# A change to a kernel

A Trainium2 kernel in Tile. Each change is traced through the code before it is run; then its result is given, and at the end why.

## The inputs

From the reference program:

~~~python
D_MODEL = 1024
BATCH = 1
SEQ = 1024
DEPTH = 1
GRID_W = 64
CTX_LEN = 256
D_HY = D_MODEL // 4
D_HG = D_MODEL // 2
D_FN = D_MODEL // 4
D_MIX = D_HY + D_HG + D_FN
HY_ORDER = 2
HY_SHORT_CONV = 3
HY_BANDS = 16
HY_EMB_DIM = 1 + 2 * HY_BANDS
HY_FILTER_HIDDEN = 64
HY_DECAY_TARGET = 1e-2
HY_FAST_DECAY_PCT = 0.3
HY_SLOW_DECAY_PCT = 1.5
D_HY_PROJ = (HY_ORDER + 1) * D_HY
HG_HEAD_DIM = 128
HG_HEADS = D_HG // HG_HEAD_DIM
HG_CHUNK = 64
HG_PROJ = 5 * D_HG
FN_GROUPS = 4
FN_GROUP_DIM = D_FN // FN_GROUPS
D_PROJ = D_HY_PROJ + HG_PROJ + D_FN
N_EXPERTS = 16
N_GROUPS = 4
EXPERTS_PER_GROUP = N_EXPERTS // N_GROUPS
TOP_K = 2
D_EXPERT = 512
N_MOD = 6
RMS_EPS = 1e-6
POS_BASE = 10000.0
kernel_name = "hybrid_hyena_hgrn2_fnet_moe_dit"
~~~

The reference program's inputs, by name, type and shape:

~~~text
x: float32 [1, 1024, 1024]
c: float32 [1, 1024]
ctx: float32 [1, 256, 1024]
c_ctx: float32 [1024]
ada_w: float32 [1, 1024, 6144]
ada_b: float32 [1, 6144]
norm1_g: float32 [1, 1024]
norm2_g: float32 [1, 1024]
w_in: float32 [1, 1024, 3584]
w_out: float32 [1, 1024, 1024]
hy_conv_w: float32 [1, 3, 768]
hy_conv_b: float32 [1, 768]
hy_filt_w1: float32 [1, 33, 64]
hy_filt_b1: float32 [1, 64]
hy_filt_w2: float32 [1, 64, 64]
hy_filt_b2: float32 [1, 64]
hy_filt_w3: float32 [1, 64, 1024]
hy_filt_freq: float32 [1, 64]
hy_bias: float32 [1, 2, 256]
hy_norm_g: float32 [1, 256]
hg_lower_bounds: float32 [1, 2, 512]
hg_norm_g: float32 [1, 512]
fn_w: float32 [1, 4, 64, 64]
fn_b: float32 [1, 256]
fn_norm_g: float32 [1, 256]
router_w: float32 [1024, 16]
router_b: float32 [16]
moe_w_gate: float32 [1, 16, 1024, 512]
moe_w_up: float32 [1, 16, 1024, 512]
moe_w_down: float32 [1, 16, 512, 1024]
final_norm_g: float32 [1024]
~~~

## The kernel

This version passes the check below. Parts that the changes do not touch are left out, as marked.

~~~python
import math
from contextlib import ExitStack
import numpy as np
import concourse.bass as bass
import concourse.tile as tile
from concourse import mybir
F32 = mybir.dt.float32
F32R = mybir.dt.float32r
I32 = mybir.dt.int32
U32 = mybir.dt.uint32
BF = mybir.dt.bfloat16
U8 = mybir.dt.uint8
AF = mybir.ActivationFunctionType
OP = mybir.AluOpType
PS = bass.MemoryType.PSUM
DR = bass.MemoryType.DRAM
P = 128
D = 1024
KD = D // P
H = P // 2
L = 1024
NT = L // P
LC = 256
EPS = 1e-6
NE = 16
# ... lines 26 to 42 left out
def shape_constants():
    c = {}
    f32 = np.float32
    quarter = D // 4
# ... lines 47 to 57 left out
    ev, od = np.arange(0, 512, 2), np.arange(1, 512, 2)
    mev = 1024 - ev
    mev[0] = 512
    order = np.concatenate([ev, od, mev, 1024 - od])
    t = np.linspace(0, 1, L, dtype=f32)
    w = (f32(2.0 * math.pi) * np.arange(L, dtype=f32) / f32(L)).astype(f32)
    bands = np.linspace(1e-4, 15, 16, dtype=f32)
    bw = (bands[:, None] * w[None]).astype(f32).astype(np.float64)
    z = np.concatenate([t[None].astype(np.float64), np.cos(bw), -np.sin(bw)], 0).astype(f32)
    c["zt"] = np.ascontiguousarray(z[:, order])
    dl = np.linspace(math.log(1e-2) / 1.5, math.log(1e-2) / 0.3, 256).astype(f32)
    dec = np.exp(-(t[:, None].astype(np.float64) * np.abs(dl)[None].astype(np.float64))).astype(f32)
    c["dec"] = np.ascontiguousarray(dec[order].reshape(8, P, 256))
    g = np.arange(512)
    def th(n):
        return np.pi * np.asarray(n, np.float64)[:, None] * (2 * g + 0.5)[None] / 1024
    te, to = th(ev), th(od)
    tabs = [np.cos(te) + np.sin(te), np.cos(te) - np.sin(te), np.cos(to) + np.sin(to), np.cos(to) - np.sin(to)]
    fw = np.stack([x.reshape(2, P, 4, P) for x in tabs])
    fw = fw.transpose(3, 2, 0, 1, 4).reshape(4, P, 8 * P)
    c["fwh"], c["fwl"] = hilo(fw)
    alt = math.sqrt(2.0) * (-1.0) ** g
    iv = np.zeros((4, P, 4 * 258))
    for i, x in enumerate(tabs):
        x = np.concatenate([x.T, alt[:, None], 0 * alt[:, None]], 1) if i == 0 else x.T
        n = x.shape[1]
        iv[i, :, : 4 * n] = x.reshape(4, P, n).transpose(1, 0, 2).reshape(P, 4 * n)
    c["ivh"], c["ivl"] = hilo(iv)
    c["alt"] = np.tile(((-1.0) ** np.arange(P)).astype(f32)[None], (1, 4))
    jj = np.arange(64)
    a64 = 2 * np.pi * (np.outer(jj, jj) % 64) / 64
    c["dft64"] = np.concatenate([np.cos(a64), np.sin(a64)], 1).astype(f32) / f32(256)
    l = np.arange(258)
    tb = []
    for n in (ev, od):
        a = 2 * np.pi * (np.outer(n, l) % 1024) / 1024
        tb += [np.cos(a), np.sin(a)]
    tb = np.stack(tb).reshape(4, 2, P, 258).transpose(2, 0, 1, 3).reshape(P, 8 * 258)
    c["fnh"], c["fnl"] = hilo(tb)
    c["alt2"] = ((-1.0) ** l).astype(f32)[None]
    s, t = np.arange(32)[:, None], np.arange(32)[None]
    lv = []
    for h in (4, 2, 1):
        lv.append((s // (2 * h) == t // (2 * h)) & (s // h != t // h))
    lv.append(s == t)
    lv.append(s // 16 == t // 16)
    c["lvm"] = np.ascontiguousarray(np.tile(np.stack(lv, 1), (4, 1, 1)).astype(f32))
    return c
MAGIC = 12582912.0
TWO_PI_HI = 6.28125
LATER = (10, 14), (22,)
POOL_Q = ()
POOL_K = (64, 32, 16, 8, 4, 2, 1)
TWO_PI_LO = 2.0 * math.pi - 6.28125
def halves(x):
    return [x[:, :512], x[:, 512:]]
def begun(task):
    first = next(task)
    def rest():
        yield first
        yield from task
    return rest()
SEQ = [x for h in range(4) for x in (("k", h, 10 + h), ("k", h, 14 + h), ("q", h, 6 + h), ("g", h, 22 + h))]
def next_proj(ct=None):
    cts = [x[2] for x in SEQ]
# ... lines 123 to 129 stand in the diff
N2POOL = (1,3,5,7)
class Weave:
    def __init__(self, tc):
        self.tc = tc
        self.clock = dict(pe=0.0, dve=0.0, act=0.0, pool=0.0, dma=0.0)
        self.done = {}
        self.ends = {}
    def load(self, name, us, at=0.0):
        c = self.clock
        c["dma"] = max(c["dma"], at) + us
        self.ends[name] = c["dma"] + 2.0
    def start(self, t):
        kind, *x = t[2]
        if kind == "need":
            return -1.0 if x[0] in self.done else None
        if kind == "pe":
            return max(t[1], self.clock["pe"])
        if kind == "v":
            return max([t[1]] + [self.clock[e] for e, us in x[0].items() if us])
        return t[1] if kind == "bg" else -1.0
    def step(self, t, s, live):
        kind, *x = t[2]
        c = self.clock
        if kind == "pe":
            t[1] = c["pe"] = s + x[0]
        elif kind in ("v", "bg"):
            end = []
            for e, us in x[0].items():
                if us:
                    c[e] = max(c[e], t[1]) + us
                    end.append(c[e])
            end = max(end, default=t[1]) + LAT * len(end)
            if kind == "v":
                t[1] = end
            elif x[1]:
                self.ends[x[1]] = end + x[2]
        elif kind == "load":
            self.load(x[0], x[1], t[1])
        elif kind == "wait":
            t[1] = max(t[1], self.ends[x[0]])
        elif kind == "set":
            self.done[x[0]] = t[1]
        elif kind == "need":
            t[1] = max(t[1], self.done[x[0]])
        elif kind == "call":
            x[0]()
        else:
            assert kind == "spawn"
            self.n += 1
            self.begin(x[0], t[1], live, x[1] if len(x) > 1 else self.n, t[4])
    def more(self, task, lead):
        if not lead:
            return next(task, None)
        with self.tc.high_priority(offset=lead):
            return next(task, None)
    def begin(self, task, at, live, rank, lead):
        r = self.more(task, lead)
        if r is not None:
            live.append([task, at, r, rank, lead])
    def run(self, *tasks, lead=()):
        live = []
        at = max(self.clock[e] for e in ("pe", "dve", "act"))
        for self.n, g in enumerate(tasks):
            self.begin(g, at, live, self.n, lead[self.n] if lead else 0)
        while live:
            s, _, t = min((s, t[3], t) for t in live if (s := self.start(t)) is not None)
            self.step(t, s, live)
            t[2] = self.more(t[0], t[4])
            if t[2] is None:
# ... lines 199 to 205 left out
class Kern:
# ... lines 207 to 215 left out
    def split(self, hi, lo, src, eng="act", leng="dve"):
        nc = self.nc
        if eng == "act":
            nc.scalar.activation(hi, src, AF.Copy)
# ... lines 220 to 249 left out
    def filters(self):
        tc = self.tc
        with tc.tile_pool(name="flo", bufs=1, side="right") as p:
            hh = p.tile([P, 512], F32R, name="hh")
            hl = p.tile([P, 512], F32R, name="hl")
            sdh = p.tile([P, 2, 512], F32R, name="sdh")
            sdl = p.tile([P, 2, 512], F32R, name="sdl")
            with tc.tile_pool(name="mlp", bufs=1, side="right") as q:
                yield from self.filter_mlp(q, hh, hl, sdh, sdl)
            with tc.tile_pool(name="flt", bufs=1, side="right") as q:
                for o in range(2):
                    yield from self.filter_spectra(q, o, hh, hl, sdh, sdl)
    def filter_mlp(self, p, hh, hl, sdh, sdl):
# ... lines 263 to 270 left out
        sides = [slice(0, H), slice(H, P)]
# ... lines 272 to 277 left out
        for i in range(2):
# ... lines 279 to 295 left out
            nc.scalar.activation(a, ps, AF.Identity, scale=fp[:, 0:1], bias=fb[:, i : i + 1])
# ... lines 297 to 305 left out
        self.split(hh, hl, h)
    def filter_spectra(self, p, o, hh, hl, sdh, sdl):
# ... lines 308 to 314 left out
        for c in range(4):
            ge, decs = [], []
            for i in (c, c + 4):
                dec = p.tile([P, 256], F32, name="dec", bufs=4)
                nc.scalar.dma_start(dec, io["dec"][i])
                decs.append(dec)
            yield T(0.65)
            pair = [self.bank() for r in range(2)]
            cs = slice(c * P, c * P + P)
            for i, (l, r) in enumerate(((hh, sdh), (hh, sdl), (hl, sdh))):
                for f in range(2):
                    k = slice(f * H, f * H + H)
                    nc.tensor.matmul(pair[f], l[k, cs], r[k, o], start=i == 0, stop=i == 2)
            yield B(1.2)
            for ps, dec in zip(pair, decs):
# ... lines 330 to 333 left out
                ge.append(g)
# ... lines 335 to 354 left out
        for b in range(4):
            th, tl = self.conv_table("fw", b, behind=self.aws[1 + b][3][:, 0, :1] if o == 0 and b < 2 else None)
            half = []
            for par in range(2):
# ... lines 359 to 371 left out
                half.append(ps)
            yield B(1.2, 0.5)
            e = p.tile([P, 512], F32, tag="fev", name="fev", bufs=1)
            nc.scalar.activation(e, half[0], AF.Copy)
# ... lines 376 to 381 left out
    def conv_table(self, kind, b, at=None, behind=None):
# ... lines 383 to 385 left out
        for i, s in enumerate("hl"):
# ... lines 387 to 390 left out
            out.append(t.rearrange("p (i f) -> p i f", i=8 if kind == "fw" else 4))
# ... lines 392 to 401 left out
    def ada_block(self, j):
        nc, io = self.nc, self.io
        ps = self.bank(name="adaps")
        for i in range(4):
# ... lines 406 to 408 left out
            else:
                n = 4 * j + i
                for m in range(max(n, self.ada_next), min(n + self.ada_bufs, 48)):
# ... lines 412 to 414 left out
                    self.awq.append(t)
# ... lines 416 to 425 left out
        nc.scalar.activation(s, ps, AF.Copy)
# ... lines 427 to 469 left out
        vec = self.nc.vector
# ... lines 471 to 490 left out
    def x_load(self, t):
        xt = self.nrm.tile([P, D], F32, name="xt", bufs=8)
        self.nc.sync.dma_start(xt, self.io["x"][t * P : t * P + P])
        self.weave.load(f"x{t}", 1.46)
        self.xts.append(xt)
    def norm1_load(self, src, g0, gn, which):
# ... lines 497 to 499 left out
        for i in range(gn):
# ... lines 501 to 506 left out
            else:
                xt = p.tile([P, D], F32, name="xt", bufs=2)
# ... lines 509 to 518 left out
            junk = p.tile([P, D], BF, name="junk", bufs=1)
            nc.scalar.activation(junk, xt, AF.Square, accum_out=ss[:, i : i + 1])
            xs.append(xt)
        yield V(1.0, 0.5)
        r = self.rstd(p, ss[:, :gn], D, "n1")
        return xs, r
    def norm1_out(self, xs, r, g0, gn, hi, lo, which):
# ... lines 526 to 530 left out
        for k in range(KD):
# ... lines 532 to 537 left out
            nc.scalar.activation(
                v, ps, AF.Identity, scale=self.scale1[:, k, which : which + 1], bias=self.shift[:, k, which : which + 1]
            )
            dst = slice(g0 * P, g0 * P + w)
# ... lines 542 to 545 left out
    def norm1(self, src, n, tiles, which):
        groups = []
        for g0 in range(0, n // P, 4):
            gn = min(4, n // P - g0)
            xs, r = yield from self.norm1_load(src, g0, gn, which)
            groups.append((xs, r, g0, gn))
# ... lines 552 to 568 left out
    def proj(self, ct, after=None, leng="dve"):
# ... lines 570 to 576 left out
        for f in range(2):
            ps = self.pbank(name="zps")
            ts = slice(f * 512, f * 512 + 512)
# ... lines 580 to 582 left out
            out.append(ps)
# ... lines 584 to 587 left out
    def hyena_in(self, ct, after, pool, tag, leng="dve"):
# ... lines 589 to 593 left out
        for f in range(2):
            nc.scalar.activation(out[:, f * 512 : f * 512 + 512], z[f], AF.Identity, scale=w1, bias=self.pcol("cb", ct))
# ... lines 596 to 611 left out
    def conv_fwd(self, o, u, p, gh, gl):
# ... lines 613 to 618 left out
        for ch in range(2):
            fold.append(self.fold(p, u[ch]))
# ... lines 621 to 625 left out
        r5 = p.tile([1, 256], F32, tag="be", name="r5", bufs=2)
# ... lines 627 to 641 left out
        for b in range(4):
# ... lines 643 to 646 left out
            for par in range(2):
                ps = self.bank(name="fwps")
                for i in range(2):
                    yield T(0.7)
                    cs = slice(i * 256, i * 256 + 256)
# ... lines 652 to 660 left out
                half.append(ps)
            tabs.append(self.conv_table(*(("fw", b + 2) if b < 2 else ("iv", b - 2))))
            yield B(5.6, 1.5, 1.3, name="cg")
            e = p.tile([P, 512], F32, tag="t2k", name="ev", bufs=2)
            nc.scalar.activation(e, half[0], AF.Copy)
# ... lines 666 to 687 left out
    def conv_inv(self, o, gh, gl, out, p):
        nc = self.nc
        late = []
        for i in range(2):
            t = p.tile([P, 2, 1024], F32R, tag=f"d{'hl'[i]}", name="ivtab", bufs=1)
            late.append(self.conv_table("iv", 2 + i, [t[:, 0], t[:, 1]]))
        yield ("wait", "cg")
        for par in range(2):
            tabs = late if par else [self.tabs.pop(0) for i in range(2)]
            for ch in range(2):
                ps = []
                for i in range(2):
# ... lines 700 to 703 left out
                    cs = slice(ch * P, ch * P + P)
# ... lines 705 to 708 left out
                    ps.append(q)
# ... lines 710 to 712 left out
                be = p.tile([P, 256], F32, name="be", bufs=2)
                nc.scalar.activation(be, ps[1], AF.Copy)
# ... lines 715 to 722 left out
    def chan_rstd(self, pool, ys, d, tag="t4", eps=EPS):
# ... lines 724 to 726 left out
        for y in ys:
# ... lines 728 to 730 left out
            sq.append(q)
        if len(sq) == 2:
            yield V(1.2)
            for f in range(2):
                c = slice(f * 512, f * 512 + 512)
# ... lines 736 to 746 left out
        for x, eng in ((rl, nc.gpsimd), (rh, nc.vector)):
            t = pool.tile([P, NT, P], F32R, tag=tag, name="dg", bufs=self.t4)
            eng.tensor_tensor(t, self.ident[:, None, :].to_broadcast([P, NT, P]), x[:, :, None].to_broadcast([P, NT, P]), op=OP.mult)
            dg.append(t.rearrange("p c t -> p (c t)"))
# ... lines 751 to 756 left out
    def hyena(self):
# ... lines 758 to 765 left out
        for o in range(2):
# ... lines 767 to 769 left out
            for ch in range(2):
# ... lines 771 to 773 left out
                x.append(t)
# ... lines 775 to 786 left out
    def fnet_weights(self):
# ... lines 788 to 794 left out
        for ch in range(2):
            for s in range(2):
                yield T(0.3)
                ps = self.bank(P, 64, name="bdps")
                for g in range(2):
                    r = slice(64 * g, 64 * g + 64)
                    nc.tensor.matmul(ps[r], dft[:, 64 * s : 64 * s + 64], w[:, 2 * ch + g], start=True, stop=True)
                yield V(0.2)
                for g in range(2):
                    r = slice(64 * g, 64 * g + 64)
# ... lines 805 to 808 left out
    def proj_out(self, cts, after=None):
        for n, ct in enumerate(cts):
# ... lines 811 to 814 left out
            for f in range(2):
                self.nc.scalar.activation(x[:, f * 512 : f * 512 + 512], z[f], AF.Copy)
            self.nc.sync.dma_start(self.zdr[ct], x)
            yield ("set", f"z{ct}")
    def fnet(self):
# ... lines 820 to 857 left out
        for d in range(2):
            q = []
            for s in range(2):
                for par in range(2):
                    yield T(0.7)
                    ps = self.bank(P, 258, name="ldft")
                    cs = slice(s * 256 + d * P, s * 256 + d * P + P)
# ... lines 865 to 869 left out
                    if s == 0 and par == 0:
                        ds = slice(d * P, d * P + P)
                        nc.tensor.matmul(ps, u5h[:, ds], self.alt2, start=False, stop=False)
                        nc.tensor.matmul(ps, u5l[:, ds], self.alt2, start=False, stop=True)
                    q.append(ps[:, :257])
# ... lines 875 to 878 left out
            nc.scalar.activation(c, q[2], AF.Copy)
# ... lines 880 to 891 left out
            ys.append(y)
# ... lines 893 to 900 left out
    def log_forget(self, k, lf, z):
        nc = self.nc
        n = k.shape[-1] // len(z)
        for i, x in enumerate(z):
            nc.scalar.activation(k[:, i * n : i * n + n], x, AF.Tanh, scale=0.5)
        nc.scalar.activation(lf, k, AF.Abs)
        nc.scalar.activation(lf, lf, AF.Ln, scale=0.5, bias=self.half)
        nc.vector.tensor_scalar(k, k, -0.5, 0.5, op0=OP.mult, op1=OP.add)
        for i, x in enumerate(z):
            c = slice(i * n, i * n + n)
            nc.vector.scalar_tensor_tensor(lf[:, c], x, 0.0, lf[:, c], op0=OP.min, op1=OP.add)
    def value_w(self):
        nc = self.nc
        for k in range(0, KD, 2):
# ... lines 915 to 918 left out
            for i in range(2):
# ... lines 920 to 922 left out
                self.wvs.append((wh, wl))
    def values(self, hi, lo, n, out):
        for t in range(n):
            ps = self.pbank(name="vps")
            c = slice(t * P, t * P + P)
# ... lines 928 to 932 left out
            self.nc.scalar.activation(out[:, t], ps, AF.Copy)
# ... lines 934 to 937 left out
        on = p.tile([P, LC], F32, name="on")
# ... lines 939 to 974 left out
    def ctx_state(self, p, v, h, k):
# ... lines 976 to 983 left out
        nc.scalar.activation(kt, ps, AF.Copy)
# ... lines 985 to 1005 left out
    def head_in(self, heads):
        nc = self.nc
        vec = nc.vector
# ... lines 1009 to 1015 left out
        for kind, h, ct in SEQ:
# ... lines 1017 to 1025 left out
            elif not early:
# ... lines 1027 to 1031 left out
            if kind == "k":
# ... lines 1033 to 1037 left out
                else:
# ... lines 1039 to 1041 left out
                    for f in range(2):
                        nc.scalar.activation(x[:, f * 512 : f * 512 + 512], z[f], AF.Copy)
                self.nlf += 1
                yield ("spawn", self.forget(r, d, x, z, self.hgs[h % 2], f"lf{self.nlf}"))
            else:
# ... lines 1047 to 1054 left out
                for f in range(2):
                    w = slice(f * 512, f * 512 + 512)
                    nc.scalar.activation(t[:, w], z[f], AF.Tanh, scale=0.5)
                yield V(1.2)
                for f in range(2):
                    w = slice(f * 512, f * 512 + 512)
# ... lines 1061 to 1075 left out
    def forget(self, r, d, x, z, pool, flag):
        nc = self.nc
        vec = nc.vector
# ... lines 1079 to 1081 left out
        for f in range(2):
            nc.scalar.activation(n[:, f * 512 : f * 512 + 512], z[f], AF.Tanh, scale=0.5)
# ... lines 1084 to 1091 left out
        nc.scalar.activation(n, n, AF.Ln, scale=0.5, bias=self.half)
        yield V(3.6)
        vec.scalar_tensor_tensor(n, x, 0.0, n, op0=OP.min, op1=OP.add)
# ... lines 1095 to 1099 left out
        here, prev = (slice(1, P), slice(0, P - 1)) if d == 0 else (slice(0, P - 1), slice(1, P))
        first = slice(0, 1) if d == 0 else slice(P - 1, P)
# ... lines 1102 to 1110 left out
    def head(self, h):
        nc, p = self.nc, self.hgp
        vec = nc.vector
        hs = slice(h * P, h * P + P)
# ... lines 1115 to 1136 left out
        def level_ops(hh, f, eq):
            c = slice(f * 512, f * 512 + 512)
# ... lines 1139 to 1143 left out
        def more(n):
            i = len(ex)
            if i < min(n, len(steps)):
                yield B(*((0.7, 1.0, 1.2) if steps[i][0] in POOL_K else (1.4, 1.0)), name=("ex", i))
                ex.append(level_exp(*steps[i]))
# ... lines 1149 to 1151 left out
        for d, (n, b, e) in enumerate(((nf, bf, 127), (nb, bb, 0))):
# ... lines 1153 to 1158 left out
            eb.append(x)
            kt = t4("kt")
            for f in range(2):
                yield T(0.35)
                ps = self.bank(name="ktps")
                for c in range(4):
                    cs = slice(c * P, c * P + P)
                    nc.tensor.transpose(ps[:, cs], kd[:, f * 512 + c * P : f * 512 + c * P + P], self.ident)
                yield V(0, 0.5)
                nc.scalar.activation(kt[:, f * 512 : f * 512 + 512], ps, AF.Copy)
# ... lines 1169 to 1184 left out
            st.append(s)
# ... lines 1186 to 1189 left out
        for i, (hh, f) in enumerate(steps + [(0, 0), (0, 1)]):
# ... lines 1191 to 1216 left out
            for c in range(4):
                for n in range(4):
# ... lines 1219 to 1223 left out
                    w = slice(c * P + a, c * P + a + 32)
                    nc.tensor.matmul(o, ek[:, w], eq[:, w], start=True, stop=True)
            if hh == 16:
                yield B(0, 0.5)
                nc.scalar.activation(scs[:, c0 : c0 + 512], sc[f], AF.Copy)
            elif f == 0:
                continue
            elif hh == 8:
                yield B(0, 0.3)
                nc.scalar.activation(strip.rearrange("p c t -> p (c t)"), ps, AF.Copy)
# ... lines 1234 to 1239 left out
        for i in range(4):
            w = slice(32 * i, 32 * i + 32)
            vec.copy_predicated(ch(scs)[w, :, w], self.lvm[w, 4, None, :].to_broadcast([32, NT, 32]), strip[w])
        qd = []
        for d, b in enumerate((bf, bb)):
# ... lines 1245 to 1248 left out
            qd.append(x)
# ... lines 1250 to 1252 left out
        for f in range(2):
            yield T(2.6)
            ps = self.bank(name="ops")
            for c in range(4 * f, 4 * f + 4):
                w = ps[:, (c % 4) * P : (c % 4) * P + P]
                cs = slice(c * P, c * P + P)
# ... lines 1259 to 1261 left out
            o.append(ps)
# ... lines 1263 to 1267 left out
        for f in range(2):
            c = slice(f * 512, f * 512 + 512)
# ... lines 1270 to 1273 left out
    def bcast_row(self, pool, src, name):
        t = pool.tile([P, D], F32, name=name, bufs=1)
        self.nc.sync.dma_start(t, src.to_broadcast([P, D]))
        return t
    def out_w(self, i, k):
        nc, p = self.nc, self.mxp
        h = p.tile([P, D], F32R, name=f"woh{i}")
        l = p.tile([P, D], F32R, name=f"wol{i}")
        for f in range(2):
            c = slice(f * 512, f * 512 + 512)
# ... lines 1284 to 1301 left out
    def mix(self, part):
        nc, p = self.nc, self.mxp
        ks = ((0, 1, 6, 7), (2, 3, 4, 5))[part]
        if part == 0:
            self.gate = self.bcast_row(p, self.mods[0:1, 0:D], "gate")
# ... lines 1307 to 1310 left out
        for i, k in enumerate(ks):
            yield B(1.2, 1.0, 2.5, name="wo")
            w.append(self.out_w(i, k))
        ys = []
        def ahead(t):
            ys.append(self.out_y(ks, slice(t * P, t * P + P)))
            if part == 0:
                x = p.tile([P, D], F32, name=f"xr{t}")
                nc.sync.dma_start(x, self.xdr[t * P : t * P + P])
                self.xr.append(x)
# ... lines 1321 to 1327 left out
        for t in range(NT):
            x = self.xr[t]
            for f in range(2):
                c = slice(f * 512, f * 512 + 512)
# ... lines 1332 to 1336 left out
                    yield B(0.6, 0.6)
                    ahead(t + 1)
                yield B(0.6, name=("x", t))
                nc.vector.tensor_add(x[:, c], x[:, c], ps)
            if part:
                yield ("spawn", self.norm2(t, x), t - NT)
        yield ("set", "mixed")
    def router_setup(self):
        yield ("need", "head0")
        nc, p, q = self.nc, self.pp, self.hgp
        vec = nc.vector
        rw = q.tile([P, KD, NE], F32, name="rw")
        nc.sync.dma_start(rw, self.io["rw"])
        ab = q.tile([P, 2, KD], F32, name="ab")
        for i in range(2):
            nc.sync.dma_start(ab[:, i], self.mods[0, (1 + i) * D : (2 + i) * D].rearrange("(k p) -> p k", p=P))
        yield V(0.6)
        vec.scalar_tensor_tensor(ab[:, 1], ab[:, 1], 1.0, self.pcol("g2", 0, KD), op0=OP.add, op1=OP.mult)
        self.rwa = self.cs
        vec.tensor_tensor(self.rwa[:, :, :NE], rw, ab[:, 1, :, None].to_broadcast([P, KD, NE]), op=OP.mult)
        vec.tensor_tensor(rw, rw, ab[:, 0, :, None].to_broadcast([P, KD, NE]), op=OP.mult)
        yield T(1.6)
        ps = self.bank(P, NE, name="lbps")
        for k in range(KD):
            nc.tensor.matmul(ps, self.ones, rw[:, k], start=k == 0, stop=k == KD - 1)
        yield V(0.1)
        self.lb = p.tile([P, NE], F32, name="lb")
        vec.tensor_copy(self.lb, ps)
        self.four = p.tile([P, NE], F32, name="four")
        vec.tensor_reduce(
            self.four, self.ident.rearrange("p (g e) -> p e g", g=4)[:, :NE], axis=mybir.AxisListType.X, op=OP.add
        )
    def norm2_setup(self):
        nc, io, p, q = self.nc, self.io, self.mxp, self.nm
        def row(src, pool, tag, bufs=1):
            t = pool.tile([P, D], F32, tag=tag, name="row", bufs=bufs)
            nc.sync.dma_start(t, src.to_broadcast([P, D]))
            return t
        a2 = self.a2 = row(self.mods[0:1, 2 * D : 3 * D], p, "gate")
        self.b2 = row(self.mods[0:1, D : 2 * D], q, "b2")
        g2 = row(io["g2"], q, "ht", 2)
        yield V(1.1)
        nc.vector.scalar_tensor_tensor(a2, a2, 1.0, g2, op0=OP.add, op1=OP.mult)
    def norm2(self, t, x):
        nc, p = self.nc, self.nm
        vec = nc.vector
        yield ("wait", ("x", t))
        if t > 2:
            yield ("need", f"n{t - 3}")
        rows = slice(t * P, t * P + P)
        nc.sync.dma_start(self.x1dr[rows], x)
        yield V(0, 1.0)
        ss = p.tile([P, 1], F32, name="ss2", bufs=3)
        junk = p.tile([P, D], BF, name="junk", bufs=1)
        nc.scalar.activation(junk, x, AF.Square, accum_out=ss)
        ht = p.tile([P, KD, P], F32, name="ht", bufs=2)
        for f in range(2):
            yield T(0.4)
            ps = self.bank(name="htps")
            for k in range(4):
                kk = 4 * f + k
                nc.tensor.transpose(ps[:, k * P : k * P + P], x[:, kk * P : kk * P + P], self.ident)
            yield V(0, 0.5)
            nc.scalar.activation(ht[:, 4 * f : 4 * f + 4].rearrange("p k t -> p (k t)"), ps, AF.Copy)
        yield V(1.0)
        r = self.rstd(p, ss, D, "n2", bufs=4)
        yield V(0, 1.0)
        if t in N2POOL:
            nc.scalar.activation(x, x, AF.Copy, scale=r)
            nc.gpsimd.tensor_tensor(x, x, self.a2, op=OP.mult)
            nc.gpsimd.tensor_tensor(x, x, self.b2, op=OP.add)
        else:
            vec.scalar_tensor_tensor(x, x, r, self.a2, op0=OP.mult, op1=OP.mult)
            vec.tensor_add(x, x, self.b2)
        nc.gpsimd.dma_start(self.h2dr[rows], x)
        yield T(0.8)
        ps = self.bank(P, P, name="lgps")
        for k in range(KD):
            g = 32 * (k % 4)
            nc.tensor.matmul(ps[g : g + 32], self.rwa[:, k], ht[:, k], start=k < 4, stop=k >= 4)
        yield V(0, 0.25)
        lt = p.tile([P, P], F32, name="lt", bufs=2)
        nc.scalar.activation(lt, ps, AF.Copy)
        yield T(0.1)
        ps = self.bank(P, NE, name="lgps")
        nc.tensor.matmul(ps, lt, self.four, start=True, stop=True)
        yield V(0.1)
        vec.scalar_tensor_tensor(self.lg[:, t], ps, r, self.lb, op0=OP.mult, op1=OP.add)
        yield ("set", f"n{t}")
    def route(self):
        nc = self.nc
        vec, p = nc.vector, self.rt
        X = mybir.AxisListType.X
        def tl(name, *sh, dt=F32, bufs=1):
            return p.tile([P, *sh], dt, name=name, bufs=bufs)
        def bc(x, *sh):
            return x.to_broadcast([P, *sh])
        lg = self.lg
        mx = tl("mx", NT)
        vec.tensor_reduce(mx, lg, axis=X, op=OP.max)
        pr = tl("pr", NT, NE)
        vec.tensor_tensor(pr, lg, bc(mx[:, :, None], NT, NE), op=OP.subtract)
        nc.scalar.activation(pr, pr, AF.Exp)
        sm = tl("sm", NT)
        vec.tensor_reduce(sm, pr, axis=X, op=OP.add)
        vec.reciprocal(sm, sm)
        vec.tensor_tensor(pr, pr, bc(sm[:, :, None], NT, NE), op=OP.mult)
        sel = tl("sel", NT, NE)
        vec.tensor_tensor(sel, pr, bc(self.rb[:, None, :], NT, NE), op=OP.add)
        s4 = sel.rearrange("p t (g j) -> p (t g) j", j=4)
        hi, lo = tl("hi", NT * 4, 2), tl("lo", NT * 4, 2)
        vec.tensor_tensor(hi, s4[:, :, 0::2], s4[:, :, 1::2], op=OP.max)
        vec.tensor_tensor(lo, s4[:, :, 0::2], s4[:, :, 1::2], op=OP.min)
        t1, t2, t3 = (tl(f"t{i}", NT * 4) for i in range(3))
        vec.tensor_tensor(t2, hi[:, :, 0], hi[:, :, 1], op=OP.min)
        vec.tensor_tensor(t3, lo[:, :, 0], lo[:, :, 1], op=OP.max)
        vec.tensor_tensor(t1, hi[:, :, 0], hi[:, :, 1], op=OP.max)
        vec.tensor_tensor(t2, t2, t3, op=OP.max)
        gs = tl("gs", NT, 4)
        vec.tensor_tensor(gs.rearrange("p t g -> p (t g)"), t1, t2, op=OP.add)
        def places(x):
            c = tl("c", NT, 4, 8, dt=BF)
            a, b = x[:, :, None, :].to_broadcast([P, NT, 4, 4]), x[:, :, :, None].to_broadcast([P, NT, 4, 4])
            vec.tensor_tensor(c[:, :, :, 4:], a, b, op=OP.is_equal)
            vec.tensor_tensor(c[:, :, :, :4], a, b, op=OP.is_gt)
            vec.tensor_tensor(c[:, :, :, 4:], c[:, :, :, 4:], self.low[:, None].to_broadcast([P, NT, 4, 4]), op=OP.mult)
            r = tl("r", NT, 4, bufs=2)
            vec.tensor_reduce(r, c, axis=X, op=OP.add)
            return r
        og = tl("og", NT, 4)
        vec.tensor_scalar(og, places(gs), 0.0, None, op0=OP.is_equal)
        vec.tensor_tensor(s4, s4, bc(og[:, :, :, None].rearrange("p t g j -> p (t g) j"), NT * 4, 4), op=OP.mult)
        sg = tl("sg", NT, 4)
        vec.tensor_reduce(sg, sel.rearrange("p t (g j) -> p t j g", j=4), axis=X, op=OP.add)
        m = tl("m", NE, NT)
        two = places(sg)
        vec.tensor_scalar(two, two, 2.0, None, op0=OP.is_lt)
        vec.tensor_tensor(
            m.rearrange("p (g j) t -> p t g j", j=4),
            two[:, :, None, :].to_broadcast([P, NT, 4, 4]),
            og[:, :, :, None].to_broadcast([P, NT, 4, 4]),
            op=OP.mult,
        )
# ... lines 1480 to 1485 left out
        vec.tensor_tensor_scan(ex, self.mt, pt, 0.0, op0=OP.mult, op1=OP.add)
        rm = self.rm.rearrange("p e t -> p (e t)")
        vec.tensor_tensor(rm, ex, pw, op=OP.add)
        vec.tensor_tensor(rm, rm, mm, op=OP.mult)
# ... lines 1490 to 1492 left out
        vec, p = self.nc.vector, self.rt
# ... lines 1494 to 1504 left out
    def route_setup(self):
# ... lines 1506 to 1517 left out
        self.rm = p.tile([P, NE, NT], F32, name="rm")
# ... lines 1519 to 1525 left out
    def slots(self, rm, b, n):
        pm = self.pm[:, :, b * P : b * P + n]
        for t in range(NT):
            self.nc.vector.tensor_scalar(pm[:, t], self.iota[:, b * P : b * P + n], rm[:, t : t + 1], None, op0=OP.is_equal)
        return pm
    def pick(self, e, pm, out, what=(0, 5)):
        nc, p = self.nc, self.mp
        vec = nc.vector
# ... lines 1534 to 1555 left out
    def gather(self, g, ix, src=None):
        self.nc.gpsimd.indirect_dma_start(
            out=self.xg[g], out_offset=None, in_=self.h2dr if src is None else src, in_offset=bass.IndirectOffsetOnAxis(ap=ix, axis=0), bounds_check=L - 1, oob_is_err=False
        )
# ... lines 1560 to 1569 left out
    def raw_w(self, e, n0=0, n1=12):
        nc, io = self.nc, self.io
        r = []
        for i in range(n0, n1):
            raw = self.mw.tile([P, D], F32, name="mraw", bufs=RAWS)
            nc.sync.dma_start(raw, io["gu"][e, i] if i < 8 else io["dn"][e, i - 8])
            r.append(raw)
# ... lines 1577 to 1582 left out
    def step_pre(self, raw, i):
        self.split(*self.pre[i], self.step_src(raw, i))
    def step_w(self, raw, i):
        if i < len(self.pre):
            return self.pre[i]
        s = i >= 16
        h, l = (self.mp.tile([P, 512], F32R, tag=f"mw{q}{s:d}", name="mw", bufs=self.nsp[s]) for q in "hl")
        self.split(h, l, self.step_src(raw, i), leng="pool" if i >= 16 and i % 4 != 3 else "dve")
        return h, l
    def moe_blocks(self, raw, blocks, extra, end=False):
        nc, p, io = self.nc, self.mp, self.io
        ws = {}
        def ahead(i):
            for j in range(max(ws, default=-1) + 1, 24):
                before = j - self.nsp[j >= 16]
                if before >= (16 if j >= 16 else len(self.pre)) and before >= i:
# ... lines 1599 to 1601 left out
        def do(place):
            for fn in extra.get(place, ()):
# ... lines 1604 to 1612 left out
        def whole(ps, s):
            nc.scalar.activation(s, ps[H:], AF.Copy)
# ... lines 1615 to 1643 left out
        for h in range(2):
# ... lines 1645 to 1659 left out
            if end and h == 0:
                for b in nb:
                    self.gather(b, blocks[b][3], self.x1dr[:L])
        ys = [p.tile([P, D], F32, name="ym", bufs=2) for b in nb]
        for f in range(2):
            c = slice(f * 512, f * 512 + 512)
# ... lines 1666 to 1675 left out
            for b in nb:
# ... lines 1677 to 1681 left out
                else:
                    z = whole(ps[b], y) if half[b] else ps[b]
                    nc.scalar.activation(y, z, AF.Identity, scale=blocks[b][1][:r])
# ... lines 1685 to 1687 left out
                self.final_norm([ys[b]], [self.xg[b]])
                nc.gpsimd.indirect_dma_start(
                    out=io["out"], out_offset=bass.IndirectOffsetOnAxis(ap=blocks[b][3], axis=0), in_=ys[b], in_offset=None, bounds_check=L - 1, oob_is_err=False
                )
                continue
            r = H if half[b] else P
            nc.gpsimd.indirect_dma_start(
                out=self.x1dr,
                out_offset=bass.IndirectOffsetOnAxis(ap=blocks[b][2][:r], axis=0),
                in_=ys[b][:r],
                in_offset=None,
                bounds_check=2 * L + P - 1,
                oob_is_err=True,
                compute_op=OP.add,
            )
    def moe_setup(self):
        nc, p = self.nc, self.mp
        self.ht = p.tile([P, 2, 4, 2, P], F32R, name="ht")
        self.pm = p.tile([P, NT, 2 * P], BF, name="pm")
        self.xg = [p.tile([P, D], F32, name=f"xg{b}") for b in range(3)] + [self.y3]
        self.xt = [p.tile([P, KD, 2, P], F32R, name=f"x{b}") for b in range(2)]
        for x in self.xg[:2]:
            nc.scalar.activation(x.rearrange("p (k t) -> p k t", t=P), self.ones[:, None].to_broadcast([P, KD, P]), AF.Copy, scale=0.0)
        for x in self.xg[2:]:
            nc.gpsimd.memset(x, 0.0)
        self.spare = p.tile([P, 1], F32, name="spare")
        nc.gpsimd.iota(self.spare, pattern=[[0, 1]], base=0, channel_multiplier=1, allow_small_or_imprecise_dtypes=True)
        self.m5 = p.tile([P, D], F32, name="m5")
        self.fg = p.tile([P, D], F32, name="fg")
        self.pk = [
            (p.tile([P, 2], I32, name=f"ix{i}"), p.tile([P, 2], I32, name=f"dx{i}"), p.tile([P, 2], F32, name=f"gw{i}"))
            for i in range(6)
        ]
    def count(self, e):
        _, (n,) = self.nc.values_load_multi_w_load_instructions(self.cnt[0:1, e : e + 1], min_val=0, max_val=L)
        return n
    def moe(self, raw, after):
        nc, tc = self.nc, self.tc
        vec = nc.vector
        rmn = self.mp.tile([P, NT], F32, name="rmn")
        pk = self.pk
        rm = self.rm
        for b in range(2):
            self.pick(0, self.slots(rm[:, 0], b, P), [x[:, b : b + 1] for x in pk[0]], (0, 2))
            self.gather(b, pk[0][0][:, b : b + 1])
        self.route_w()
        self.pick(0, self.pm, pk[0], (2, 5))
        self.pick(1, self.slots(rm[:, 1], 0, 2 * P), pk[1])
        for i in range(len(self.pre)):
            self.step_pre(raw, i)
        for b in range(2):
            for f in range(2):
                self.moe_x(b, b, f)
        self.gather(0, pk[1][0][:, 0:1])
        for t, row in ((self.m5, self.mods[0:1, 3 * D : 4 * D]), (self.fg, self.io["fg"])):
            nc.gpsimd.tensor_copy(t[:, :1], self.xg[1][:, :1])
            nc.sync.dma_start(t, row.to_broadcast([P, D]))
        after_n = self.count(0)
        for e in range(NE):
            n = after_n
            if e + 1 < NE:
                after_n = self.count(e + 1)
                after = after + self.raw_w(e + 1, len(after))
            extra, second = {}, {}
            if e + 2 < NE:
                nxt = pk[(e + 2) % 3]
                def choose(e=e, nxt=nxt):
                    self.pick(e + 2, self.pm, nxt)
                extra["half0"] = [lambda e=e: self.slots(rm[:, e + 2], 0, 2 * P)]
                extra["down0"] = [choose]
            if e + 1 < NE:
                for f in range(2):
                    extra[f"down{2 + f}"] = [lambda f=f: self.moe_x(0, 0, f)]
                    second[f"down{4 + f}"] = [lambda f=f: self.moe_x(1, 1, f)]
                second["start"] = [lambda e=e: self.gather(1, pk[(e + 1) % 3][0][:, 1:2])]
                if e + 2 < NE:
                    extra["down3"].append(lambda nxt=nxt: self.gather(0, nxt[0][:, 0:1]))
                extra["down6"] = [lambda a=after, i=i: self.step_pre(a, i) for i in range(2)]
                extra["down7"] = [lambda a=after, i=i: self.step_pre(a, i) for i in range(2, len(self.pre))]
            def pairs(j, pk):
                blocks = [(self.xt[b], pk[2][:, b : b + 1], pk[1][:, b : b + 1], pk[0][:, b : b + 1], False) for b in range(2)]
                less = [blocks[0], (*blocks[1][:4], True)]
                end = e == NE - 1
                beside = {}
                if end and j == 0:
                    for t in range(0, NT, 2):
                        beside[f"down{4 + t // 2}"] = [lambda t=t: self.final(xs, t)]
                def joined(*beside):
                    return {k: sum((d.get(k, []) for d in beside), []) for k in set().union(*beside)}
                def run(b):
                    if e + 1 < NE and j == 0:
                        with tc.If(after_n > P) as more_next:
                            self.moe_blocks(raw, b, joined(extra, second))
                        with more_next.Else():
                            self.moe_blocks(raw, b, extra)
                    else:
                        self.moe_blocks(raw, b, joined(extra, second, beside), end)
                def last():
                    with tc.If(n > 256 * j + P) as two:
                        if end:
                            run(blocks)
                        else:
                            with tc.If(n > 256 * j + P + H) as full:
                                run(blocks)
                            with full.Else():
                                run(less)
                    with two.Else():
                        run(blocks[:1])
                if j == 3:
                    return last()
                follow = self.pk[3 + j]
                def bring():
                    vec.tensor_scalar(rmn, rm[:, e], -256.0 * (j + 1), None, op0=OP.add)
                    self.pick(e, self.slots(rmn, 0, 2 * P), follow)
                    for b in range(2):
                        self.gather(2 + b, follow[0][:, b : b + 1])
                with tc.If(n > 256 * (j + 1)) as another:
                    ex = {"half0": [bring]}
                    for b in range(2):
                        for f in range(2):
                            ex[f"down{4 + 2 * b + f}"] = [lambda b=b, f=f: self.moe_x(2 + b, b, f)]
                    self.moe_blocks(raw, blocks, joined(ex, beside), end)
                    pairs(j + 1, follow)
                with another.Else():
                    last()
            if e == NE - 1:
                xs = self.final_load()
            pairs(0, pk[e % 3])
            raw, after = after, []
    def final_load(self):
        xs = []
        for t in range(NT):
            x = self.mw.tile([P, D], F32, name="mraw", bufs=RAWS)
            self.nc.sync.dma_start(x, self.x1dr[t * P : t * P + P])
            xs.append(x)
        return xs
    def final_norm(self, xs, junk, pool=()):
        nc, p = self.nc, self.mp
        ss = p.tile([P, 2], F32, name="fss", bufs=2)[:, : len(xs)]
        for i, x in enumerate(xs):
            nc.scalar.activation(junk[i], x, AF.Square, accum_out=ss[:, i : i + 1])
        r = self.rstd(p, ss, D, "nf")
        for i, x in enumerate(xs):
            if i in pool:
                nc.scalar.activation(x, x, AF.Copy, scale=r[:, i : i + 1])
# ... lines 1833 to 1840 left out
def body(tc, io):
    nc = tc.nc
    with ExitStack() as ctx:
        def pool(name, side=None, es=ctx, **kw):
            return es.enter_context(tc.tile_pool(name=name, bufs=1, side=side, **kw))
        K = Kern(tc, io)
        W = K.weave = Weave(tc)
        K.side = "right"
        K.pp = pool("pp")
        K.small = pool("small")
        mps = ExitStack()
        K.psc = mps.enter_context(tc.tile_pool(name="psc", bufs=4, space=PS))
        K.psp = mps.enter_context(tc.tile_pool(name="psp", bufs=4, space=PS))
        dr = ctx.enter_context(tc.tile_pool(name="dr", bufs=1, space=DR))
        K.kdr = dr.tile([2, 4, P, 1024], F32, name="kdr")
        K.xdr = dr.tile([L, D], F32, name="xdr")
        K.x1dr = dr.tile([2 * L + P, D], F32, name="x1dr")
        K.h2dr = dr.tile([L, D], F32, name="h2dr")
        K.udr = dr.tile([6, P, L], F32, name="udr")
        K.zdr = dr.tile([28, P, L], F32, name="zdr")
        K.zout = set()
        K.ydr = dr.tile([KD, P, L], F32, name="ydr")
        K.mods = dr.tile([1, 4 * D], F32, name="mods")
        K.wq, K.zq = {}, {}
# ... lines 1865 to 1867 left out
        K.hx = hx
        early, tabs, wu = ExitStack(), ExitStack(), ExitStack()
        K.nrm = pool("nrm", es=early)
        K.adap = pool("adap", es=early)
        K.tabp = pool("tab", "right", tabs)
        K.alt = K.tabp.tile([1, 512], F32R, name="alt")
# ... lines 1874 to 1876 left out
        K.aws, K.xts = [], []
# ... lines 1878 to 1885 left out
        K.lg = K.small.tile([P, NT, NE], F32, name="lg")
        def first():
            yield from K.ada_first()
            yield ("set", "mod")
        def open_w():
            early.close()
            K.wp = pool("wp", es=left)
            K.wu = pool("wu", es=wu)
        def shorts(cts, after):
            for ct in cts:
                yield from K.hyena_in(ct, ct + 1 if ct < 5 else after, K.wu, "u")
        def hidden():
            yield from K.norm1(io["x"], L, K.hx_tiles, 0)
            yield ("call", open_w)
            yield from shorts(range(3), None)
        W.run(first(), hidden(), filters, lead=(0, 0, LEAD))
        K.t4 = 4
        with ExitStack() as es:
            K.hyp = pool("hyp", "right", es)
            def projs():
                yield from shorts(range(3, 6), 26)
                yield from K.proj_out((26, 27, *LATER[0]))
            W.run(K.hyena(), projs())
        tabs.close()
        W.run(K.proj_out(LATER[1]))
        K.hgv = pool("hgv", "right", right)
        K.hg_setup()
        with ExitStack() as es:
            K.wv = pool("wv", es=es)
            K.wvs = []
            K.ada_bufs = 2
            K.awq, K.ada_next = [], 16
            K.adap = pool("adap2", "right", es)
            K.nrm = pool("nrm2", "right", es)
            cx = pool("cx", "right", es)
            K.hch = cx.tile([P, KD, LC], F32R, name="hch")
            K.hcl = cx.tile([P, KD, LC], F32R, name="hcl")
            def context():
                yield from K.norm1(io["ctx"], LC, lambda: (K.hch, K.hcl), 1)
                yield ("set", "hc")
            def vals():
                yield from K.value_w()
                yield ("set", "wv")
                yield from K.values(K.hxh, K.hxl, NT, K.v)
            def states():
                yield ("need", "wv")
                yield ("need", "hc")
                yield from K.ctx_states(cx)
            W.run(K.ada_rest(), context(), states(), vals())
        wu.close()
        heads, fn = ExitStack(), ExitStack()
        K.hgs = [pool(f"hg{i}", "right", heads) for i in range(2)]
        K.ptp = pool("pt", "right", heads)
        K.fnp = pool("fnp", "right", fn)
        K.hd = [{} for h in range(4)]
        K.t4 = 2
        def open_heads():
            fn.close()
            K.hgp = pool("hgp", "right", heads)
            K.t4 = 4
        mx, rt, n2, es, mp = ExitStack(), ExitStack(), ExitStack(), ExitStack(), ExitStack()
        K.raws = []
        def open_mix():
            left.close()
            K.mxp = pool("mx", es=mx)
        def open_moe():
            heads.close()
            right.close()
# ... lines 1954 to 1960 stand in the diff
            yield from K.head_in(range(4))
            yield ("call", open_mix)
            yield from K.mix(0)
        def outs():
            yield from K.fnet()
            yield ("call", open_heads)
            yield from K.heads()
            yield ("call", open_moe)
            yield from K.mix(1)
        W.run(outs(), ins(), K.router_setup())
        for n in range(RAWN[NT], RAWS):
            K.raws += K.raw_w(n // 12, n % 12, n % 12 + 1)
        raw, after = K.raws[:12], K.raws[12:]
        K.route()
        n2.close()
        mx.close()
        with es:
            K.mp = pool("mp", es=mp)
            K.nsp = (5, 5)
            K.moe_setup()
            mps.close()
            K.psm = es.enter_context(tc.tile_pool(name="psm", bufs=1, space=PS))
            K.moe(raw, after)
            mp.close()
            rt.close()
def lay_out(i):
    f = {k: np.asarray(v) for k, v in i.items()}
    def cm(v):
        return v.reshape(-1, P).T
    c = np.ascontiguousarray
    prm = np.empty((P, NPRM), np.float32)
    for name, v in (
        ("g1", cm(f["norm1_g"][0])),
        ("adab", cm(f["ada_b"][0, : 2 * D])),
        ("cw", f["hy_conv_w"][0].reshape(3, 6, P).transpose(2, 1, 0).reshape(P, 18)),
        ("cb", cm(f["hy_conv_b"][0])),
        ("hyb", f["hy_bias"][0].reshape(4, P).T),
        ("hyg", cm(f["hy_norm_g"][0])),
        ("hgg", cm(f["hg_norm_g"][0])),
        ("fnb", cm(f["fn_b"][0])),
        ("fng", cm(f["fn_norm_g"][0])),
        ("g2", cm(f["norm2_g"][0])),
    ):
        prm[:, PC[name][0] : PC[name][1]] = v
    sel = np.zeros((P, 2), np.float32)
    for g in range(4):
        for j in range(2):
            sel[32 * g + j, j] = 1
    w_in = f["w_in"][0]
    gate, up = (f[n][0].reshape(NE, 4, 2, P, 2, 256) for n in ("moe_w_gate", "moe_w_up"))
    return dict(
        ident=np.eye(P, dtype=np.float32),
        tri=np.triu(np.ones((P, P), np.float32)) - 1,
        sel=sel,
        prm=prm,
        x=f["x"][0],
        ctx=f["ctx"][0],
        cct=c(np.stack([cm(f["c"][0]), cm(f["c_ctx"])], -1)),
        ada=c(f["ada_w"][0].reshape(KD, P, 12, 512).transpose(2, 1, 0, 3)),
        adabr=c(f["ada_b"][:, 2 * D :]),
        win=c(w_in.reshape(KD, P, 28, P).transpose(2, 1, 0, 3)),
        wi=c(w_in[:, 2304:2816].reshape(KD, P, 512)),
        wout=f["w_out"][0].reshape(KD, P, D),
        fw1=f["hy_filt_w1"][0],
        fw2=f["hy_filt_w2"][0],
# ... lines 2026 to 2031 left out
        gu=c(np.stack([gate, up], 5).transpose(0, 4, 1, 3, 2, 5, 6).reshape(NE, KD, P, D)),
        dn=f["moe_w_down"][0].reshape(NE, 4, P, D),
# ... lines 2034 to 2036 left out
def kernel(**inputs):
# ... lines 2038 to 2045 left out
    io["out"] = nc.dram_tensor("out_0_dram", (L, D), F32, kind="ExternalOutput").ap()
# ... lines 2047 to 2049 left out
    return np.asarray(r.results[0]["out_0_dram"]).reshape(1, L, D)
~~~

## The check

Each version is built for the chip and then run in the instruction-level simulator with its race detector on. The run must end, and the outputs must be finite and agree with the reference within bounds. A version can fail by a data race, a semaphore race, a deadlock, NaN or inf, wrong values, a read of memory that it has not written, or a refusal by the build. The simulator fills memory that was never written with NaN and refuses most reads of bytes that still belong to an earlier tile. Tile gives a tile its slot at its first write; tiles of one tag take their slots in the order in which the code first writes them, while other ready work may be reordered; a deadlock over slots is found when the kernel is built.

## Change 1, to the kernel above

~~~diff
--- before.py
+++ after.py
@@ -123,7 +123,7 @@
     rest = cts[cts.index(ct) + 1 :] if ct is not None else cts
     return next((x for x in rest if not any(x in l for l in LATER)), None)
 LAT = 0.25
-RAWS = 18
+RAWS = 17
 RAWN = (0, 2, 4, 5, 6, 7, 8, 9, 10)
 LEAD = 0
 XAT = (3, 7, 11, 15)
@@ -1954,7 +1954,7 @@
             K.rp = pool("rp", "right", es)
             K.route_setup()
             K.mw = pool("mw", "right", es)
-            K.pre = [[K.mw.tile([P, 512], F32R, name=f"pre{s}{i}") for s in "hl"] for i in range(4)]
+            K.pre = [[K.mw.tile([P, 512], F32R, name=f"pre{s}{i}") for s in "hl"] for i in range(5)]
             K.rt = pool("rt", "right", rt)
             K.nm = pool("nm", "right", n2)
         def ins():
~~~

### Trace

1. Hunk 1: `RAWS = 18` becomes 17. It is the `bufs` of tag `mraw` ([P, 1024] F32, 4096 bytes per partition) in `raw_w` and `final_load`, and the bound of `for n in range(RAWN[NT], RAWS)`. Hunk 2: `K.pre` grows from 4 to 5 pairs of [P, 512] F32R in the same pool `mw`, which moves every use of `len(self.pre)`.

2. Space. The tag loses 1 × 4096 = 4096 bytes; `pre` gains 2 × 512 × 4 = 4096 bytes. The pool `mw` keeps its size, so nothing above or below it moves.

3. Does the new pair have a writer before its first read? `for i in range(len(self.pre)): self.step_pre(raw, i)` covers i = 0..4 for expert 0. Later, `down6` does 0, 1 and `down7` does `range(2, len(self.pre))` = 2, 3, 4. `step_w` returns `self.pre[4]` for i = 4. Yes, written under that name.

4. Rotation of the `mw` step tiles, `nsp = (5, 5)`: steps 5..15 use the 5-slot ring. For j = 9, before = 4, below `len(self.pre)` = 5, a fresh slot. For j = 10, before = 5, which waits until step 5 is consumed. For j = 15, before = 10. For j = 16..20, before is under 16. The arithmetic follows the new length.

5. Which raw tile holds a step? `gu` has 8 tiles of 1024 columns and there are 16 gate/up steps of 512 columns. The layout (half, 4, P, 2, gate/up, 256) makes steps 2k and 2k+1 the two halves of raw[k]; the body of `step_src` is left out, but the shapes and the 24 steps over 12 tiles give this. Steps 0..4 thus use raw[0], raw[1] and the first half of raw[2]. Step 5 still reads raw[2] inside `moe_blocks`.

6. First trip, e = 0. `K.raws` has 17 tiles: raw = 0..11, after = 12..16. `raw_w(1, 5)` adds 17..23. Tiles 17 and 18 follow raw[0] and raw[1], released by the first `step_pre`; tile 19 follows raw[2], read in the `If`. Does the `If` need tile 19? Its `down6` and `down7` read after[0..2] = 12..14, already loaded. No cycle.

7. Middle trip, e = 1. raw = 12..23, new tiles 24..35. Tiles 24..28 take places of 7..11, finished with expert 0. The block reads after[0..2] = 24..26 only. Tiles from 31 (place of 14) can load after the block. No cycle.

8. Last trip, e = 15. raw = tiles 180..191. No `raw_w` is issued; instead `xs = self.final_load()` makes eight more `mraw` tiles, 192..199, before `pairs(0, ...)`. With 17 slots they follow 175..182. Tiles 175..179 belong to expert 14: free. Tiles 180 and 181 are raw[0] and raw[1], both fully split by expert 14's `down6`/`down7`: free. Tile 182 is raw[2], whose second half is step 5, split by `step_w(raw, 5)` inside expert 15's blocks.

9. Does something inside those blocks need tile 199? For end and j == 0, `beside[f"down{4 + t // 2}"] = [lambda t=t: self.final(xs, t)]` runs for t = 0, 2, 4, 6, taking xs in pairs through xs[7]; the body of `final` is left out, but xs is its only tile argument. Every branch of `pairs(0)` joins `beside`. The DMA filling xs[7] stands before the `If`, outside it, and an `If` is scheduled as one unit.

10. So the load of xs[7] waits for raw[2]'s release, that release waits for step 5 in the `If`, and the `If` reads xs[7]. Would a free choice of slot escape? Raw[2..11] hold 10 slots, xs needs 8, total 18 against 17. It would not.

11. Cross-check against the unchanged constants: 18 slots put tiles 192..199 behind 174..181, the last being raw[1], steps 2 and 3, both in a four-entry `pre`. The count 10 + 8 = 18 fits exactly. The fifth `pre` entry frees only half of raw[2], so it does not pay for the lost slot.

12. Forecast: legality, space and initialisation close. The slot cycle at the last expert holds on every schedule and would be met when the kernel is scheduled, before any value is computed.

Verdict before the run: it deadlocks (chance of passing: 4 in 100).

### Result

The version deadlocked.

~~~text
DeadlockException: Deadlock detected!
Tile mraw_95174 (needed by I-95175, InstDMACopy from kernel.py::1821) is waiting for a slot of tag 'mraw' (without tag= or offset=, a tile's tag is its name) of pool 'mw' (bufs=17); all of that tag's slots are held by mraw_89918, mraw_89920, mraw_89922, mraw_89924, mraw_89926, mraw_89928, mraw_89930, mraw_89932, mraw_89934, mraw_89936, mraw_95160, mraw_95162, mraw_95164, mraw_95166, mraw_95168, mraw_95170, mraw_95172.
If the tiles on a line above must be live at the same time, raise bufs= for their tag or give some of them another tag.
  line 2047, in kernel: with tile.TileContext(nc) as tc:
~~~

## Trying a fix

Steps 8 to 10 found it: the ten older holders of `mraw` are raw[2] to raw[11] of expert 15, the seven newer ones xs[0] to xs[6], and `mraw_95174` is xs[7], against `bufs=17`. `RAWS = 17` set it off; one long-lived tile must go.

~~~diff
--- before.py
+++ after.py
@@ -1773,4 +1773,5 @@
                     for t in range(0, NT, 2):
                         beside[f"down{4 + t // 2}"] = [lambda t=t: self.final(xs, t)]
+                    beside["down4"].append(lambda: nc.sync.dma_start(xs[0], self.x1dr[L - P : L]))
                 def joined(*beside):
                     return {k: sum((d.get(k, []) for d in beside), []) for k in set().union(*beside)}
@@ -1817,8 +1818,9 @@
     def final_load(self):
         xs = []
-        for t in range(NT):
+        for t in range(NT - 1):
             x = self.mw.tile([P, D], F32, name="mraw", bufs=RAWS)
             self.nc.sync.dma_start(x, self.x1dr[t * P : t * P + P])
             xs.append(x)
+        xs.append(xs[0])
         return xs
     def final_norm(self, xs, junk, pool=()):
~~~

Ten raw tiles and seven xs tiles fill 17 slots exactly, with no new space. In each branch `down4` finishes xs[0], then reloads it with the last 128 rows for `down7`; Tile orders the reload behind the earlier uses. Expert 15 adds nothing to `x1dr`, so the rows are final. The risk is the left-out body of `final`, which likely uses only its pair and stores it before the reload, and the left-out `do`. Chance of passing: 85 in 100.

The patched version passed the check.

The run confirms that ten raw tiles and seven `xs` tiles fit 17 slots, and that the values hold; the patched version was not run on a chip. The patch cures the fault and keeps both lines of the change. It gives up the early load of the last 128 rows, which now waits for the first use of `xs[0]`. The forecast guessed at the left-out bodies of `final` and `do`; the run bears it out.

## Why change 1 failed

The rule that decides the case is in the description of Tile: an `If` is scheduled as one unit, so a load that stands before it and feeds it cannot take a slot that only the `If` frees. Before the change, `RAWS = 18` protected these lines: it covered the ten raw tiles that the blocks still read and the eight tiles of `final_load`. The fifth `pre` pair releases no whole raw tile.

On a chip. The build stops while the instructions are being ordered, so no program exists and nothing reaches a chip.

The trace in hindsight. The forecast was right. Steps 8 to 10 decided it, and they hold: `final_load` before the blocks, `xs` read inside them, and "total 18 against 17". Step 5 inferred the mapping of raw tiles to steps without the body of `step_src`, and step 9 relied on `xs[7]` reaching `final`, whose body is left out; the ten held tiles support the first, and the stuck eighth load fits the second. Step 11's reading of the 18-slot version as an exact fit agrees with the pass of the patched version, which needs one tile less and has one slot less. The failing run stopped before it could test step 3; the patched version keeps both buffer sizes and passed with them.

To carry over. When a change takes a slot from a tag to pay for another buffer, count, for every trip and not least the last, the tiles of that tag that must be live together, including loads issued before an `If` whose body reads them. A staging buffer that relieves only half of a tile frees no slot.
